# A change to a kernel

A Trainium2 kernel in raw Bass. Each change is traced through the code before it is run; then its result is given, and at the end why.

## The inputs

From the reference program:

~~~python
D_MODEL = 2048
BATCH = 1
SEQ = 256
DEPTH = 1
MLA_HEADS = 16
MLA_QK_DIM = 128
MLA_V_DIM = 128
MLA_Q_RANK = 512
MLA_KV_RANK = 256
IDX_HEADS = 16
IDX_DIM = 64
IDX_TOPK_MAX = 256
Q_BLOCK = 128
GLA_HEADS = 4
GLA_KEY_DIM = D_MODEL // 2
GLA_VAL_DIM = D_MODEL
GLA_GATE_RANK = 16
GLA_GATE_TAU = 16.0
GLA_CHUNK = 64
FFN_HIDDEN = -(-8 * D_MODEL // (3 * 256)) * 256
N_MIXERS = 2
DEEPNORM_ALPHA = (2 * DEPTH) ** 0.25
DEEPNORM_BETA = (8 * DEPTH) ** -0.25
NORM_EPS = 1e-5
kernel_name = "hybrid_dsa_gla_deepnorm"
_drawn_inputs = setup_inputs
def setup_inputs(seed: int = 0) -> dict:
    key = jax.random.key(seed)
    ks = iter(jax.random.split(key, 64))
    def nrm(shape, scale):
        return jax.random.normal(next(ks), shape, jnp.float32) * scale
    def gain(n):
        return 1.0 + nrm((n,), 0.02)
    D, F = D_MODEL, FFN_HIDDEN
    beta = DEEPNORM_BETA
    inp = {"x": nrm((BATCH, SEQ, D), 1.0)}
    inp["l0_w_in"] = nrm((D, MLA_Q_RANK + MLA_KV_RANK + IDX_DIM + IDX_HEADS), D ** -0.5)
    inp["l0_q_norm"] = gain(MLA_Q_RANK)
    inp["l0_kv_norm"] = gain(MLA_KV_RANK)
    inp["l0_w_uq"] = nrm((MLA_Q_RANK, MLA_HEADS * MLA_QK_DIM), MLA_Q_RANK ** -0.5)
    inp["l0_w_qidx"] = nrm((MLA_Q_RANK, IDX_HEADS * IDX_DIM), MLA_Q_RANK ** -0.5)
    inp["l0_w_uk"] = nrm((MLA_HEADS, MLA_QK_DIM, MLA_KV_RANK), MLA_KV_RANK ** -0.5)
    inp["l0_w_uv"] = nrm((MLA_HEADS, MLA_KV_RANK, MLA_V_DIM), MLA_KV_RANK ** -0.5)
    inp["l0_w_out"] = nrm((MLA_HEADS * MLA_V_DIM, D), beta * (MLA_HEADS * MLA_V_DIM) ** -0.5)
    inp["l0_ln1_g"] = gain(D)
    inp["l0_ln1_b"] = nrm((D,), 0.02)
    inp["l0_ffn_gate"] = nrm((D, F), D ** -0.5)
    inp["l0_ffn_up"] = nrm((D, F), D ** -0.5)
    inp["l0_ffn_down"] = nrm((F, D), beta * F ** -0.5)
    inp["l0_ln2_g"] = gain(D)
    inp["l0_ln2_b"] = nrm((D,), 0.02)
    inp["l1_w_in"] = nrm((D, 2 * GLA_KEY_DIM + 2 * GLA_VAL_DIM + GLA_GATE_RANK), D ** -0.5)
    inp["l1_w_gk_up"] = nrm((GLA_GATE_RANK, GLA_KEY_DIM), GLA_GATE_RANK ** -0.5)
    inp["l1_b_gk"] = nrm((GLA_KEY_DIM,), 0.1)
    inp["l1_head_norm"] = gain(GLA_VAL_DIM // GLA_HEADS)
    inp["l1_w_out"] = nrm((GLA_VAL_DIM, D), beta * GLA_VAL_DIM ** -0.5)
    inp["l1_ln1_g"] = gain(D)
    inp["l1_ln1_b"] = nrm((D,), 0.02)
    inp["l1_ffn_gate"] = nrm((D, F), D ** -0.5)
    inp["l1_ffn_up"] = nrm((D, F), D ** -0.5)
    inp["l1_ffn_down"] = nrm((F, D), beta * F ** -0.5)
    inp["l1_ln2_g"] = gain(D)
    inp["l1_ln2_b"] = nrm((D,), 0.02)
    return inp
def setup_inputs(seed=0):
    import zlib
    import numpy as np
    out = dict(_drawn_inputs(seed))
    spreads = {}
    factors = {'l0_q_norm': 5.219,
     'l0_kv_norm': 8.0,
     'l0_ln1_g': 2.674,
     'l0_ln1_b': 2.734,
     'l0_ln2_g': 2.791,
     'l0_ln2_b': 2.75}
    for name, (base, spread) in spreads.items():
        noise = np.random.default_rng([zlib.crc32(name.encode()), seed]).standard_normal(out[name].shape)
        drawn = base * np.exp(spread * noise) if base else spread * noise
        out[name] = __import__('jax').numpy.asarray(drawn.astype(out[name].dtype))
    for name, factor in factors.items():
        out[name] = (out[name] * factor).astype(out[name].dtype)
    return out
~~~

## The kernel

This version passes the check below. Parts that the changes do not touch are left out, as marked.

~~~python
from contextlib import ExitStack
import numpy as np
import concourse.bass as bass
from concourse import mybir
F32 = mybir.dt.float32
F32R = mybir.dt.float32r
ACT = mybir.ActivationFunctionType
ALU = mybir.AluOpType
AX = mybir.AxisListType
P = 128
D = 2048
S = 256
TOK = S // P
KD = D // P
Q_RANK = 512
KV_RANK = 256
IDX_DIM = 64
IDX_HEADS = 16
HEADS = 16
HD = 128
TOPK = min(256, S // 4)
FFN = 5632
KF = FFN // P
ALPHA = 2.0 ** 0.25
EPS = 1e-5
ATTN_SCALE = HD ** -0.5
IDX_SCALE = (IDX_HEADS ** -0.5) * (IDX_DIM ** -0.5)
W_IN = Q_RANK + KV_RANK + IDX_DIM + IDX_HEADS
KQ = Q_RANK // P
KV = KV_RANK // P
GH = 4
GROUPS = HEADS // GH
KEYS = S + P
MASKED = 1e30
NOT_CAUSAL = -3.0e38
TAKEN = -3.4e38
NOT_TAKEN = -3.2e38
RAW_ELEMS = 2048
HALF = RAW_ELEMS // 2
RING = 4
IN_COLS = S + W_IN
IN_SLOTS = 7
IN_RING = 3
IN_HELD = 6
IN_CUT = S + Q_RANK
TWO_PARTS = 4
IN_SPLITS = KD + TWO_PARTS
WARM = 5
TURN_AT = 2
TURN_OUT = (4, 5, 6, 7)
R_QIDX = IN_SPLITS // 2
R_GROUP = 12
R_OUT = R_GROUP + 2 * GROUPS
R_FFN = R_OUT + KD
R_DOWN = R_FFN + 2 * KF
POOL_NORM = HEADS - GH
EARLY = 6
TILE_AFTER = (6, 10)
PIECE_OF = {s: s + EARLY for s in range(4 * GROUPS - EARLY)}
MORE = range(2 * R_GROUP + 4, 2 * R_GROUP + 8)
SPLIT_OF = {s: 2 * R_GROUP + 10 + s for s in range(10)}
SPLIT_OF.update({13: 2 * R_OUT + 4, 15: 2 * R_OUT + 5, 17: 2 * R_OUT + 6, 18: 2 * R_OUT + 7})
RELU = 3
CHUNKS = D // 512
LAST_PARTS = ((0, 0, 512), (1, 0, 512), (2, 0, 256), (2, 256, 512))
GC = 512
COL_GROUPS = D // GC
OUT_K = HALF // GC
OUT_HALVES = KD // OUT_K
DOWN_K = (2, 1) * 4 + (2, 2) * 8
DOWN_BLOCKS = len(DOWN_K) // 2
DOWN_K0 = tuple(sum(DOWN_K[:h]) for h in range(len(DOWN_K)))
HELD = len(DOWN_K) - 2 * RING
M_PIECE = (1, 1, 2, 2)
M_PER_GROUP = sum(M_PIECE)
M_GROUP = 4
M_OUT = M_GROUP + GROUPS * M_PER_GROUP
M_DOWN = M_OUT + COL_GROUPS
def first_bank(s):
    g, j = divmod(s, 4)
    return M_GROUP + M_PER_GROUP * g + sum(M_PIECE[:j])
FC = 2 * P
TILES = FFN // FC
TILE_HALVES = KD // 2
GU_EARLY = 5
T1_CHUNKS = (2, 3, 0, 1)
T1_HALVES = (4, 5, 6, 7, 0, 1, 2, 3)
USED_FFN = KD - 1 + (OUT_HALVES - 1) * COL_GROUPS
USED_DOWN = USED_FFN + 3 + (TILE_HALVES - 1) * (TILES - 1)
AFTER_IN = {R_QIDX: IN_SPLITS - 3, R_QIDX + 1: IN_SPLITS - 2, R_QIDX + 2: IN_SPLITS, R_QIDX + 3: IN_SPLITS}
def in_parts(k):
    if k < TWO_PARTS:
        return (2 * k, 0, IN_CUT), (2 * k + 1, IN_CUT, IN_COLS)
    return ((k + TWO_PARTS, 0, IN_COLS),)
def fills(r):
    return (r - R_QIDX) // RING + 1
def layer_kernel(nc, a):
    ctx = ExitStack()
    with ctx:
        def sb(name, shape, dt=F32):
            return ctx.enter_context(nc.sbuf_tensor(name, shape, dt))
        def sem(name):
            return ctx.enter_context(nc.semaphore(name))
        raw = sb("raw", [P, RING, RAW_ELEMS])
        w_hi = sb("w_hi", [P, RING, HALF], F32R)
        w_lo = sb("w_lo", [P, RING, HALF], F32R)
        base_a = nc.sbuf_base
        act_t = sb("act_t", [P, KD, 2, S], F32R)
        base_r = nc.sbuf_base
        hid_t = sb("hid_t", [P, KF, 2, S], F32R)
        xn = sb("xn", [P, TOK, D])
        ident = sb("ident", [P, P])
        diag = sb("diag", [P, P])
        sig = sb("sig", [P, TOK, FC])
        hid = sb("hid", [P, TOK, FC])
        turned = sb("turned", [P, 2, S])
        stats = sb("stats", [P, TOK, COL_GROUPS * 6])
        small = sb("small", [P, 28])
        def at(base):
            offset = [base]
            def place(name, shape, dt=F32):
                t = nc.alloc_sbuf_tensor_at(name, shape, dt, offset=offset[0])
                offset[0] += int(np.prod(shape[1:])) * 4
                return t
            return place
        place = at(base_a)
        q_t = place("q_t", [P, 2, GH, S])
        k_t = place("k_t", [P, 2, GH, S])
        v_a = place("v_a", [P, 2, TOK, GH * HD])
        score = place("score", [P, KEYS])
        work = place("work", [P, KEYS])
        key_bias = place("key_bias", [P, KEYS])
        top8 = place("top8", [P, TOK, 8])
        place = at(base_a)
        in_hi = place("in_hi", [P, IN_RING, IN_COLS], F32R)
        in_lo = place("in_lo", [P, IN_RING, IN_COLS], F32R)
        place = at(base_r)
        held_hi = place("held_hi", [P, IN_HELD, IN_COLS], F32R)
        held_lo = place("held_lo", [P, IN_HELD, IN_COLS], F32R)
        place = at(base_a)
        out_hi = place("out_hi", [P, RING, HALF], F32R)
        out_lo = place("out_lo", [P, RING, HALF], F32R)
        place = at(base_r + HEADS * 2 * S * 4)
        gu_hi = place("gu_hi", [P, GU_EARLY, HALF], F32R)
        gu_lo = place("gu_lo", [P, GU_EARLY, HALF], F32R)
        place = at(base_r)
        down_hi = place("down_hi", [P, RING, HALF], F32R)
        down_lo = place("down_lo", [P, RING, HALF], F32R)
        place = at(base_r)
        o_t = place("o_t", [P, HEADS, 2, S], F32R)
        relu = place("relu", [P, RELU, KEYS])
        neg_s = place("neg_s", [P, 2, KEYS])
        prob = place("prob", [P, 3, KEYS])
        prob_t = place("prob_t", [P, 2, KEYS])
        v_b = place("v_b", [P, TOK, GH * HD])
        place = at(base_r)
        more_hi = place("more_hi", [P, 4, HALF], F32R)
        more_lo = place("more_lo", [P, 4, HALF], F32R)
        place = at(base_r + 2 * IN_HELD * IN_COLS * 4)
        PROJ = Q_RANK + KV_RANK + 2 * IDX_DIM + IDX_HEADS
        proj = place("proj", [P, TOK, PROJ])
        cq_t = place("cq_t", [P, KQ, 2, S], F32R)
        ckv_t = place("ckv_t", [P, KV, 2, S], F32R)
        kidx_t = place("kidx_t", [P, S])
        qidx_t = place("qidx_t", [P, IDX_HEADS * IDX_DIM // P, S])
        sq = place("sq", [P, Q_RANK])
        not_causal = place("not_causal", [P, KEYS])
        masked = place("masked", [P, P])
        rms_g = place("rms_g", [P, KQ + KV])
        ln1_rows = at(base_r + (KF * 2 * S - 2 * D) * 4)("ln1_rows", [P, 2, D])
        ln2_rows = at(base_a)("ln2_rows", [P, 2, D])
        ssq = small[:, 0:4]
        rms_v = small[:, 4:8]
        rstd4 = small[:, 8:12]
        rms_r = small[:, 24:28]
        mean_var = small[:, 12:16]
        ln_s = small[:, 18:20]
        ln_r = small[:, 20:22]
        table_in = sb("table_in", [P, 2])
        eps = sb("eps", [P, 1])
        row_min = sb("row_min", [P, 2, TOK])
        row_sum = sb("row_sum", [P, 2, TOK])
        row_inv = sb("row_inv", [P, 2, TOK])
        acc = ctx.enter_context(nc.psum_tensor("acc", [P, 4, 512], F32))
        tp = ctx.enter_context(nc.psum_tensor("tp", [P, 4, 512], F32))
        raw_full = [sem(f"raw_full{i}") for i in range(RING)]
        in_first = sem("in_first")
        in_full = [sem(f"in_full{i}") for i in range(IN_SLOTS)]
        warm_set = sem("warm_set")
        table_set = sem("table_set")
        rms_full = sem("rms_full")
        xn_full = sem("xn_full")
        ln1_rows_full = sem("ln1_rows_full")
        ln2_rows_full = sem("ln2_rows_full")
        out_done = sem("out_done")
        hi_done = sem("hi_done")
        lo_done = sem("lo_done")
        pe_used = sem("pe_used")
        ident_done = sem("ident_done")
        ssq_done = sem("ssq_done")
        rms_var = sem("rms_var")
# ... lines 202 to 235 left out
        aggr_done = sem("aggr_done")
        eps_set = sem("eps_set")
        sqrt_done = sem("sqrt_done")
        diag_done = sem("diag_done")
        shift_full = sem("shift_full")
        y_gained = sem("y_gained")
        rstd_done = sem("rstd_done")
        x1_scaled = sem("x1_scaled")
        x1_done = sem("x1_done")
# ... lines 245 to 247 left out
        out_begun = sem("out_begun")
        ffn_full = sem("ffn_full")
        ffn_sig = sem("ffn_sig")
        ffn_hid = sem("ffn_hid")
# ... lines 252 to 260 left out
        def flat(name):
            return a[name].rearrange("n p e -> (n p) e")
        w_out_rows, w_gu_rows, w_down_rows = flat("w_out"), flat("w_gu"), flat("w_down")
        def used_out(g, h):
            n = OUT_HALVES - 1
            return (pe_used, KD - 1 + n * g + h + 1) if h < n else (acc_full, M_OUT + g + 1)
        def used_ffn(i, h):
            n = TILE_HALVES - 1
            return (pe_used, USED_FFN + 3 + n * (i - 1) + h + 1) if h < n else (ffn_full, i + 1)
        def hid_of(i, x):
            tile = hid_flat[:, bass.ds(i * 4 * S, 4 * S)].rearrange("p (c x s) -> p c x s", c=2, x=2)
            return tile[:, :, x, :]
        def used_down(g, h):
            n = len(DOWN_K) - 1
            return (pe_used, USED_DOWN + n * g + h + 1) if h < n else (acc_full, M_DOWN + g + 1)
        def split_place(v):
            return (more_hi, more_lo) if v in MORE else (w_hi, w_lo)
        def before_split(v):
            if v < 2 * R_QIDX + RING or v in MORE:
                return None
            return used_static(v - RING if v - RING not in MORE else v - 2 * RING)
        values = (v_a[:, 0, :, :], v_a[:, 1, :, :], v_b)
        def used_static(v):
            if v < 2 * R_GROUP:
                return acc_full, v - 2 * R_QIDX + 1
            if v < 2 * R_OUT:
                return acc_full, first_bank(v - 2 * R_GROUP + 1)
            return used_out(*divmod(v - 2 * R_OUT, OUT_HALVES))
        @block.sync
        def _(sp):
            def load(r, slot, dst_elems, src):
                sp.wait_ge(lo_done, AFTER_IN.get(r, 2 * r - 6) if isinstance(r, int) else 2 * r - 6)
                sp.dma_start(raw[:, slot, 0:dst_elems], src).then_inc(raw_full[slot], 16)
            sp.dma_start(raw_in[:, 0, 0:IN_CUT], a["x_w"][0][:, 0:IN_CUT]).then_inc(in_first, 16)
            sp.dma_start(raw_in[:, 0, IN_CUT:IN_COLS], a["x_w"][0][:, IN_CUT:IN_COLS]).then_inc(in_full[0], 16)
            for k in range(1, KD):
                if k >= IN_SLOTS:
                    sp.wait_ge(lo_done, in_parts(k - IN_SLOTS)[-1][0] + 1)
                sp.dma_start(raw_in[:, k % IN_SLOTS, :], a["x_w"][k]).then_inc(in_full[k % IN_SLOTS], 16)
            def rows(dst, first, full):
                for n in range(2):
                    row = a["ln_rows"][first + n:first + n + 1, :].broadcast_to([P, D])
                    sp.dma_start(dst[:, n, :], row).then_inc(full, 16)
            for n in range(2):
                load(R_QIDX + n, (R_QIDX + n) % RING, RAW_ELEMS, a["w_qidx"][n])
            for g in range(GROUPS):
                r = R_GROUP + 2 * g
                load(r, r % RING, RAW_ELEMS, a["w_uq"][g])
                load(r + 1, (r + 1) % RING, RAW_ELEMS, a["w_ukv"][g])
                if g == 0:
                    sp.dma_start(xn[:], a["x"].rearrange("(t p) d -> p t d", p=P)).then_inc(xn_full, 16)
            with sp.Fori(0, COL_GROUPS) as g:
                for j in range(RING):
                    load(R_OUT + RING * g + j, j, RAW_ELEMS,
                         w_out_rows[bass.ds(g * P, P), j * RAW_ELEMS:(j + 1) * RAW_ELEMS])
            sp.wait_ge(pv_full, HEADS)
            rows(ln1_rows, 0, ln1_rows_full)
            with sp.Fori(0, TILES) as i:
                for j in range(RING):
                    load(R_FFN + RING * i + j, j, RAW_ELEMS,
                         w_gu_rows[bass.ds(i * P, P), j * RAW_ELEMS:(j + 1) * RAW_ELEMS])
            def load_down(g, b):
                k0, k1 = DOWN_K0[2 * b], DOWN_K0[2 * b] + DOWN_K[2 * b] + DOWN_K[2 * b + 1]
                load(R_DOWN + DOWN_BLOCKS * g + b, b % RING, (k1 - k0) * GC,
                     w_down_rows[bass.ds(g * P, P), k0 * GC:k1 * GC])
            for b in range(RING):
                load_down(0, b)
            sp.wait_ge(ffn_full, TILES)
            rows(ln2_rows, 2, ln2_rows_full)
            for b in range(RING, DOWN_BLOCKS):
                load_down(0, b)
            with sp.Fori(1, COL_GROUPS) as g:
                for b in range(DOWN_BLOCKS):
                    load_down(g, b)
            def store(n, t, c, c0=0, c1=512):
                sp.wait_ge(y_done, n)
                sp.dma_start(a["out"][t * P:(t + 1) * P, c * 512 + c0:c * 512 + c1],
                             xn[:, t, c * 512 + c0:c * 512 + c1]).then_inc(out_done, 16)
            for c in range(CHUNKS):
                store(c + 1, 0, c)
            store(CHUNKS + 1, 1, CHUNKS - 1)
            for n, (c, c0, c1) in enumerate(LAST_PARTS):
                store(CHUNKS + 2 + n, 1, c, c0, c1)
            sp.wait_ge(out_done, 16 * (CHUNKS + 1 + len(LAST_PARTS)))
        @block.scalar
        def _(act):
            def load_table(func):
                act.activation(table_in[:, 1:2], table_in[:, 0:1], func)
# ... lines 349 to 364 left out
            def hi_static(v):
                r, half = divmod(v, 2)
                if half == 0:
                    act.wait_ge(raw_full[r % RING], 16 * fills(r))
                if before_split(v) is not None:
                    act.wait_ge(*before_split(v))
                act.activation(split_place(v)[0][:, v % RING, :], raw[:, r % RING, half * HALF:(half + 1) * HALF],
                               ACT.Copy).then_inc(hi_done, 1)
            def take(m, dst):
                act.wait_ge(acc_full, m + 1)
                src = acc[:, m % 4, :]
                if len(dst.shape) == 3:
                    src = src.rearrange("p (n s) -> p n s", s=S)
                act.activation(dst, src, ACT.Copy).then_inc(taken, 1)
            def take_qidx(m):
                take(m, qidx_t[:, 2 * m:2 * m + 2, :])
            def take_piece(s):
                g, j = divmod(s, 4)
                m = first_bank(s)
                if j < 2:
                    take(m, q_t[:, g % 2, 2 * j:2 * j + 2, :])
                elif j == 2:
                    for n in range(2):
                        take(m + n, k_t[:, g % 2, 2 * n:2 * n + 2, :])
                else:
                    for t in range(TOK):
                        take(m + t, values[g % 3][:, t, :])
# ... lines 392 to 395 left out
            def square(n, src, width):
                if n > 0:
                    act.wait_ge(ssq_done, n)
                act.activation(sq[:, 0:width], src, ACT.Square,
                               accum_out=ssq[:, n:n + 1]).then_inc(ssq_done, 1)
            c_kv, c_idx = Q_RANK, Q_RANK + KV_RANK
            c_end = c_idx + 2 * IDX_DIM + IDX_HEADS
            def take_kv(t):
                act.wait_ge(in_kv_full, t + 1)
                act.activation(proj[:, t, c_kv:c_idx + IDX_DIM], acc[:, 2 * t + 1, 0:KV_RANK + IDX_DIM],
                               ACT.Copy).then_inc(proj_done, 1)
                act.activation(proj[:, t, c_idx + IDX_DIM:c_end], acc[:, 2 * t + 1, KV_RANK:W_IN - Q_RANK],
                               ACT.Copy).then_inc(proj_done, 1)
                act.wait_ge(proj_done, 2 * t + 1)
                square(TOK + t, proj[:, t, c_kv:c_idx], KV_RANK)
# ... lines 411 to 420 left out
            def c_hi_step(n):
                act.wait_ge(proj_t, n + 1)
                dst = cq_t[:, n, 0, :] if n < KQ else ckv_t[:, n - KQ, 0, :]
                act.activation(dst, tp[:, n % 4, (n // 4) * S:(n // 4 + 1) * S], ACT.Copy,
                               scale=rms_g[:, n:n + 1]).then_inc(c_hi, 1)
# ... lines 426 to 463 left out
            for s in range(HEADS + 4):
# ... lines 465 to 470 left out
                if s < HEADS:
                    for t in range(TOK):
                        act.wait_ge(min_done, 2 * s + t + 1)
                        cols = slice(0, P) if t == 0 else slice(P, KEYS)
                        act.activation(prob[:, s % 3, cols], neg_s[:, s % 2, cols], ACT.Exp, scale=-1.0,
                                       bias=row_min[:, s % 2, t:t + 1],
                                       accum_out=row_sum[:, s % 2, t:t + 1]).then_inc(exp_done, 1)
                if s in PIECE_OF:
                    take_piece(PIECE_OF[s])
                if s in SPLIT_OF:
                    hi_static(SPLIT_OF[s])
            def hi_loop(used, raw_count, half, slot, n=HALF, first=None):
                first = half * n if first is None else first
                if half == 0:
                    act.wait_ge(raw_full[slot], 16 * raw_count)
                act.wait_ge(*used)
                act.activation(w_hi[:, (2 * slot + half) % RING, 0:n], raw[:, slot, first:first + n],
                               ACT.Copy).then_inc(hi_done, 1)
            def out_half(h, g):
                hi_loop(used_out(g, h - 4) if h >= 4 else used_out(g - 1, h + 4), fills(R_OUT + h // 2) + g,
                        h % 2, h // 2)
            with act.Fori(1, COL_GROUPS - 1) as g:
                for h in range(OUT_HALVES):
                    out_half(h, g)
            def hi_static_to(dst, used, r, half):
                if half == 0:
                    act.wait_ge(raw_full[r % RING], 16 * fills(r))
                if used is not None:
                    act.wait_ge(*used)
                act.activation(dst, raw[:, r % RING, half * HALF:(half + 1) * HALF], ACT.Copy).then_inc(hi_done, 1)
            for h in range(OUT_HALVES):
                r = R_OUT + RING * (COL_GROUPS - 1) + h // 2
                if h < RING:
                    hi_static_to(out_hi[:, h, :], None, r, h % 2)
                else:
                    hi_static_to(w_hi[:, h - RING, :], used_out(COL_GROUPS - 2, h), r, h % 2)
            for j in range(GU_EARLY):
                hi_static_to(gu_hi[:, j, :], None, R_FFN + j // 2, j % 2)
            def sqrt_step(t, n):
                act.wait_ge(aggr_done, n)
                act.activation(ln_s[:, t:t + 1], mean_var[:, 2 * t + 1:2 * t + 2], ACT.Sqrt,
                               bias=eps[:]).then_inc(sqrt_done, 1)
            def turned_hi(t, n):
                c = T1_CHUNKS[n] if t == 1 else n
                act.wait_ge(xt_full, CHUNKS * t + n + 1)
                src = tp[:, c, :].rearrange("p (k s) -> p k s", s=P)
                act.activation(act_t[:, 4 * c:4 * c + 4, 0, t * P:(t + 1) * P], src, ACT.Copy).then_inc(xt_hi, 1)
            def late_hi(h):
                hi_static_to(w_hi[:, h % RING, :], used_out(COL_GROUPS - 1, h), R_FFN + h // 2, h % 2)
            act.wait_ge(eps_set, 1)
            load_table(ACT.Sqrt)
            sqrt_step(0, 1)
            turned_hi(0, 0)
            turned_hi(0, 1)
            turned_hi(0, 2)
            late_hi(5)
            turned_hi(0, 3)
            late_hi(6)
            late_hi(7)
            sqrt_step(1, 2)
            for n in range(CHUNKS):
                turned_hi(1, n)
            def silu_step(i, c):
                act.wait_ge(ffn_full, i + 1)
                act.activation(sig[:], acc[:, 2 * c:2 * c + 2, 0:FC], ACT.Silu).then_inc(ffn_sig, 1)
            def hid_hi(i):
                act.wait_ge(ffn_turned, i + 1)
                act.activation(hid_of(i, 0), turned[:], ACT.Copy).then_inc(ffn_hi, 1)
            def ffn_tile(i, c):
                for h in range(TILE_HALVES):
                    used = used_ffn(i - 1, h + RING) if h < RING else used_ffn(i, h - RING)
                    hi_loop(used, fills(R_FFN + h // 2) + i, h % 2, h // 2)
                    if h == 3:
                        silu_step(i - 1, 1 - c)
                    if h == 6:
                        hid_hi(i - 1)
            ffn_tile(1, 1)
            with act.Fori(1, TILES // 2) as i:
                ffn_tile(2 * i, 0)
                ffn_tile(2 * i + 1, 1)
            def down_half(h, g):
                n = len(DOWN_K)
                used = used_down(g, h - 4) if h >= 4 else \
                    used_ffn(TILES - 1, h + 4) if isinstance(g, int) and g == 0 else used_down(g - 1, h + n - 4)
                hi_loop(used, fills(R_DOWN + h // 2) + DOWN_BLOCKS // RING * g, h % 2, h // 2 % RING,
                        n=DOWN_K[h] * GC, first=h % 2 * HALF)
            for h in range(len(DOWN_K)):
                down_half(h, 0)
                if h == 3:
                    silu_step(TILES - 1, 1)
                if h == 6:
                    hid_hi(TILES - 1)
            with act.Fori(1, COL_GROUPS - 1) as g:
                for h in range(len(DOWN_K)):
# ... lines 565 to 578 left out
        def _(dve):
            dve.memset(sig[:], 0.0).then_inc(warm_set, 1)
            def lo_in(k):
                for v, c0, c1 in in_parts(k):
                    dve.wait_ge(hi_done, v + 1)
                    if k < KD - IN_HELD:
                        hi_, lo_ = in_hi[:, k % IN_RING, c0:c1], in_lo[:, k % IN_RING, c0:c1]
                    else:
                        n = k - KD + IN_HELD
                        hi_, lo_ = held_hi[:, n, c0:c1], held_lo[:, n, c0:c1]
                    dve.tensor_tensor(lo_, raw_in[:, k % IN_SLOTS, c0:c1], hi_, ALU.subtract).then_inc(lo_done, 1)
            def lo_static(v):
                r, half = divmod(v, 2)
                dve.wait_ge(hi_done, v + 1)
                dve.tensor_tensor(w_lo[:, v % RING, :], raw[:, r % RING, half * HALF:(half + 1) * HALF],
                                  w_hi[:, v % RING, :], ALU.subtract).then_inc(lo_done, 1)
# ... lines 595 to 598 left out
            def rms_chain(n, width):
                cols = slice(TOK * n, TOK * n + TOK)
                mean, root, inv = rstd4[:, cols], rms_v[:, cols], rms_r[:, cols]
                dve.wait_ge(ssq_done, TOK * n + TOK)
                dve.tensor_scalar(mean, ssq[:, cols], 1.0 / width, EPS, ALU.mult, ALU.add).then_inc(rms_var, 1)
                dve.wait_ge(rms_sqrt, n + 1)
                dve.reciprocal(inv, root).then_inc(rms_inv, 1)
                dve.wait_ge(rms_inv, 4 * n + 1)
                dve.tensor_tensor(root, inv, inv, ALU.mult).then_inc(rms_inv, 1)
                dve.wait_ge(rms_inv, 4 * n + 2)
                dve.scalar_tensor_tensor(out=root, in0=root, scalar=-0.5, in1=mean, op0=ALU.mult,
                                         op1=ALU.mult).then_inc(rms_inv, 1)
                dve.wait_ge(rms_inv, 4 * n + 3)
                dve.scalar_tensor_tensor(out=mean, in0=root, scalar=1.5, in1=inv, op0=ALU.add,
                                         op1=ALU.mult).then_inc(rms_inv, 1)
                dve.wait_ge(rms_inv, 4 * n + 4)
            def c_lo_step(n):
                dve.wait_ge(c_hi, n + 1)
                hi_, lo_ = (cq_t[:, n, 0, :], cq_t[:, n, 1, :]) if n < KQ else \
                    (ckv_t[:, n - KQ, 0, :], ckv_t[:, n - KQ, 1, :])
                dve.scalar_tensor_tensor(out=lo_, in0=tp[:, n % 4, (n // 4) * S:(n // 4 + 1) * S],
                                         scalar=rms_g[:, n:n + 1], in1=hi_, op0=ALU.mult,
                                         op1=ALU.subtract).then_inc(c_lo, 1)
            rms_chain(0, Q_RANK)
            dve.tensor_scalar(proj[:, 1, 0:Q_RANK], acc[:, 2, :], rstd4[:, 1:2], None,
                              ALU.mult).then_inc(proj_q1_done, 1)
            for n in range(KQ):
                c_lo_step(n)
# ... lines 627 to 660 left out
            dve.wait_ge(top_step, 4 * (TOPK // 8))
            dve.tensor_scalar(key_bias[:], work[:], NOT_TAKEN, MASKED, ALU.is_gt, ALU.mult).then_inc(bias_raw, 1)
            dve.wait_ge(bias_raw, 1)
            dve.wait_ge(mask_done, 2)
            dve.tensor_tensor(key_bias[:, 0:P], key_bias[:, 0:P], masked[:], ALU.max).then_inc(bias_done, 1)
            dve.wait_ge(bias_done, 1)
            for s in range(HEADS + 4):
# ... lines 668 to 695 left out
                if POOL_NORM < s <= HEADS:
                    dve.wait_ge(inv_done, s)
                    dve.wait_ge(prob_done, 2 * (s - 1))
                    for t, cols in blocks:
                        dve.tensor_scalar(prob[:, (s - 1) % 3, cols], prob[:, (s - 1) % 3, cols],
                                          row_inv[:, s % 2, t:t + 1], None, ALU.mult).then_inc(prob_done, 1)
            def lo_loop(v, half, slot, n=HALF, first=None):
                first = half * n if first is None else first
                dve.wait_ge(hi_done, v + 1)
                h = (2 * slot + half) % RING
                dve.tensor_tensor(w_lo[:, h, 0:n], raw[:, slot, first:first + n], w_hi[:, h, 0:n],
                                  ALU.subtract).then_inc(lo_done, 1)
            def residual(g, t, m0, n0):
                part = xn[:, t, g * GC:(g + 1) * GC]
                if t == 0:
                    dve.wait_ge(acc_t0_full, m0 - M_OUT + g + 1)
                else:
                    dve.wait_ge(acc_full, m0 + g + 1)
                dve.scalar_tensor_tensor(out=part, in0=part, scalar=ALPHA, in1=acc[:, 2 * (g % 2) + t, :],
                                         op0=ALU.mult, op1=ALU.add).then_inc(res_done, 1)
                dve.wait_ge(res_done, n0 + TOK * g + t + 1)
                dve.bn_stats(stats[:, t, 6 * g:6 * g + 6], part).then_inc(stat_done, 1)
            def lo_to(dst, src_hi, v, slot, half, n=HALF):
                dve.wait_ge(hi_done, v + 1)
                dve.tensor_tensor(dst, raw[:, slot, half * HALF:half * HALF + n], src_hi,
                                  ALU.subtract).then_inc(lo_done, 1)
# ... lines 722 to 734 left out
            dve.scalar_tensor_tensor(out=acc[:, 3, :], in0=xn[:, 1, 3 * GC:4 * GC], scalar=ALPHA, in1=acc[:, 3, :],
                                     op0=ALU.mult, op1=ALU.add).then_inc(res_done, 1)
            for j in range(GU_EARLY):
                lo_to(gu_lo[:, j, :], gu_hi[:, j, :], 2 * R_FFN + j, j // 2, j % 2)
            def row_var(t, n):
                dve.wait_ge(stat_done, TOK * COL_GROUPS * ((n + 1) // 2) - 1 + t)
                dve.bn_aggr(mean_var[:, 2 * t:2 * t + 2], stats[:, t, :]).then_inc(aggr_done, 1)
            def row_rstd(t, n):
                dve.wait_ge(sqrt_done, n)
                dve.reciprocal(ln_r[:, t:t + 1], ln_s[:, t:t + 1]).then_inc(rstd_done, 1)
                dve.wait_ge(rstd_done, n)
            def row_stats(t, n):
                row_var(t, n)
                row_rstd(t, n)
            def centre(t, c, rows_, scaled):
                part = xn[:, t, c * 512:(c + 1) * 512]
                src = acc[:, 3, :] if (t, c) == (1, 3) else part
                dve.scalar_tensor_tensor(out=part, in0=src, scalar=mean_var[:, 2 * t:2 * t + 1],
                                         in1=rows_[:, 0, c * 512:(c + 1) * 512], op0=ALU.subtract,
                                         op1=ALU.mult).then_inc(scaled, 1)
            def shift(t, c, rows_, scaled, done, n=None):
                part = xn[:, t, c * 512:(c + 1) * 512]
                dve.wait_ge(scaled, CHUNKS * t + (c if n is None else n) + 1)
                dve.scalar_tensor_tensor(out=part, in0=part, scalar=ln_r[:, t:t + 1],
                                         in1=rows_[:, 1, c * 512:(c + 1) * 512], op0=ALU.mult,
                                         op1=ALU.add).then_inc(done, 1)
            def normalize(t, rows_, scaled, done):
                for c in range(CHUNKS):
                    centre(t, c, rows_, scaled)
                    if c > 0:
                        shift(t, c - 1, rows_, scaled, done)
                shift(t, CHUNKS - 1, rows_, scaled, done)
            def turned_lo(t, n):
                c = T1_CHUNKS[n] if t == 1 else n
                dve.wait_ge(xt_hi, CHUNKS * t + n + 1)
                dve.tensor_tensor(act_t[:, 4 * c:4 * c + 4, 1, t * P:(t + 1) * P],
                                  tp[:, c, :].rearrange("p (k s) -> p k s", s=P),
                                  act_t[:, 4 * c:4 * c + 4, 0, t * P:(t + 1) * P], ALU.subtract).then_inc(xt_lo, 1)
            def late_lo(h):
                lo_loop(2 * R_FFN + h, h % 2, h // 2)
            def last_residual(n_acc, n_res):
                part = xn[:, 0, 3 * GC:4 * GC]
                dve.wait_ge(acc_t0_full, n_acc)
                dve.scalar_tensor_tensor(out=part, in0=part, scalar=ALPHA, in1=acc[:, 2, :], op0=ALU.mult,
                                         op1=ALU.add).then_inc(res_done, 1)
                dve.wait_ge(res_done, n_res)
                dve.bn_stats(stats[:, 0, 18:24], part).then_inc(stat_done, 1)
# ... lines 782 to 789 left out
            def centre_1(n):
                centre(1, T1_CHUNKS[n], ln1_rows, x1_scaled)
            def shift_1(n):
                shift(1, T1_CHUNKS[n], ln1_rows, x1_scaled, x1_done, n)
# ... lines 794 to 810 left out
            def gate_up(i, c):
                dve.wait_ge(ffn_sig, i + 1)
                dve.tensor_tensor(hid[:], sig[:], acc[:, 2 * c:2 * c + 2, FC:2 * FC], ALU.mult).then_inc(ffn_hid, 1)
            def turn_hid(i, to):
                if to[0] == 0:
                    dve.wait_ge(ffn_hid, i + 1)
                for b in to:
                    for n in range(4):
                        src = hid[32 * n:32 * n + 32, :, :].rearrange("p t (c f) -> p t c f", c=2)
                        dst = turned[32 * b:32 * b + 32, :, :].rearrange("p c (t s) -> p t c s", t=TOK)
                        last = dve.transpose(dst[:, :, :, 32 * n:32 * n + 32], src[:, :, :, 32 * b:32 * b + 32])
                if to[-1] == 3:
                    last.then_inc(ffn_turned, 1)
            def hid_lo(i):
                dve.wait_ge(ffn_hi, i + 1)
                dve.tensor_tensor(hid_of(i, 1), turned[:], hid_of(i, 0), ALU.subtract).then_inc(ffn_lo, 1)
            def ffn_tile(i, c):
                for h in range(TILE_HALVES):
                    lo_loop(2 * R_FFN + TILE_HALVES * i + h, h % 2, h // 2)
                    if h == 3:
                        gate_up(i - 1, 1 - c)
                        turn_hid(i - 1, (0, 1))
                    if h == 4:
                        turn_hid(i - 1, (2, 3))
                    if h == 6:
                        hid_lo(i - 1)
            ffn_tile(1, 1)
            with dve.Fori(1, TILES // 2) as i:
                ffn_tile(2 * i, 0)
                ffn_tile(2 * i + 1, 1)
            for g in range(COL_GROUPS):
                for h in range(len(DOWN_K)):
# ... lines 843 to 848 left out
                    if g == 0 and h == 3:
                        gate_up(TILES - 1, 1)
                        turn_hid(TILES - 1, (0, 1))
                    if g == 0 and h == 4:
                        turn_hid(TILES - 1, (2, 3))
                    if g == 0 and h == 6:
                        hid_lo(TILES - 1)
                    if g > 0 and h in (2, 4):
                        residual(g - 1, h // 2 - 1, M_DOWN, TOK * COL_GROUPS)
            dve.wait_ge(*used_down(COL_GROUPS - 1, HELD - 1))
            dve.scalar_tensor_tensor(out=acc[:, 3, :], in0=xn[:, 1, 3 * GC:4 * GC], scalar=ALPHA, in1=acc[:, 3, :],
                                     op0=ALU.mult, op1=ALU.add).then_inc(res_done, 1)
            dve.wait_ge(ln2_rows_full, 32)
            for c in range(CHUNKS - 1):
                part = xn[:, 1, c * 512:(c + 1) * 512]
                dve.tensor_tensor(part, part, ln2_rows[:, 0, c * 512:(c + 1) * 512], ALU.mult).then_inc(y_gained, 1)
            last_residual(M_DOWN - M_OUT + COL_GROUPS, 2 * TOK * COL_GROUPS)
            row_stats(0, 3)
            normalize(0, ln2_rows, y_scaled, y_done)
            dve.wait_ge(acc_full, M_DOWN + COL_GROUPS)
            dve.bn_stats(stats[:, 1, 18:24], acc[:, 3, :]).then_inc(stat_done, 1)
            row_stats(1, 4)
            dve.scalar_tensor_tensor(out=ln_s[:, 0:1], in0=mean_var[:, 2:3], scalar=-1.0, in1=ln_r[:, 1:2],
                                     op0=ALU.mult, op1=ALU.mult).then_inc(rstd_done, 1)
            dve.wait_ge(rstd_done, 5)
            dve.tensor_scalar(diag[:], ident[:], ln_s[:, 0:1], None, ALU.mult).then_inc(diag_done, 1)
            part = xn[:, 1, 3 * GC:4 * GC]
            dve.scalar_tensor_tensor(out=part, in0=acc[:, 3, :], scalar=mean_var[:, 2:3],
                                     in1=ln2_rows[:, 0, 3 * GC:4 * GC], op0=ALU.subtract,
                                     op1=ALU.mult).then_inc(y_scaled, 1)
            dve.wait_ge(y_scaled, CHUNKS + 1)
            dve.scalar_tensor_tensor(out=part, in0=part, scalar=ln_r[:, 1:2], in1=ln2_rows[:, 1, 3 * GC:4 * GC],
                                     op0=ALU.mult, op1=ALU.add).then_inc(y_done, 1)
            for c, c0, c1 in LAST_PARTS:
                part = xn[:, 1, c * 512 + c0:c * 512 + c1]
                dve.wait_ge(shift_full, c + 1)
                dve.scalar_tensor_tensor(out=part, in0=part, scalar=ln_r[:, 1:2], in1=tp[:, c, c0:c1], op0=ALU.mult,
                                         op1=ALU.add).then_inc(y_done, 1)
        @block.gpsimd
        def _(pool):
            pool.memset(table_in[:], 1.0).then_inc(table_set, 1)
            pool.memset(eps[:], EPS).then_inc(eps_set, 1)
            pool.memset(ident[:], 0.0).then_inc(ident_done, 1)
            pool.wait_ge(ident_done, 1)
            pool.affine_select(out=ident[:], in_=ident[:], compare_op=ALU.not_equal, fill=1.0, base=0,
                               pattern=[[-1, P]], channel_multiplier=1).then_inc(ident_done, 1)
            pool.wait_ge(hi_done, IN_SPLITS - IN_HELD)
            pool.dma_start(rms_g[:], a["rms_g_t"]).then_inc(rms_full, 16)
            blocks = ((0, slice(0, P), P), (1, slice(P, KEYS), S))
            pool.memset(not_causal[:], 0.0).then_inc(mask_set, 1)
            pool.memset(masked[:], 0.0).then_inc(mask_set, 1)
            pool.wait_ge(mask_set, 2)
            for t, cols, n in blocks:
                half_set = pool.affine_select(out=not_causal[:, cols], in_=not_causal[:, cols],
                                              compare_op=ALU.is_ge, fill=NOT_CAUSAL, base=t * P,
                                              pattern=[[-1, n]], channel_multiplier=1)
            half_set.then_inc(mask_done, 1)
            pool.affine_select(out=masked[:], in_=masked[:], compare_op=ALU.is_ge, fill=MASKED, base=0,
                               pattern=[[-1, P]], channel_multiplier=1).then_inc(mask_done, 1)
            def lo_pool(v):
                pool.wait_ge(hi_done, v + 1)
                pool.wait_ge(lo_done, v)
                w = v % RING
                pool.tensor_tensor(more_lo[:, w, :], raw[:, v // 2 % RING, v % 2 * HALF:(v % 2 + 1) * HALF],
                                   more_hi[:, w, :], ALU.subtract).then_inc(lo_done, 1)
            pool.wait_ge(score_step, 2 * IDX_HEADS)
            for v in MORE:
                lo_pool(v)
            for s in range(POOL_NORM):
                pool.wait_ge(inv_done, s + 1)
                for t, cols, n in blocks:
                    pool.tensor_scalar(prob[:, s % 3, cols], prob[:, s % 3, cols],
                                       row_inv[:, (s + 1) % 2, t:t + 1], None, ALU.mult).then_inc(prob_done, 1)
        @block.tensor
        def _(pe):
            pe.wait_ge(warm_set, 1)
            for _ in range(WARM):
                pe.matmul(tp[:, 0, 0:S], sig[:, 0, 0:P], sig[:, 1, :], start=True, stop=True)
            def in_product(k, t, b):
                c0, c1 = ((S, IN_CUT), (IN_CUT, IN_COLS))[b]
                tok = slice(t * P, (t + 1) * P)
                if k < KD - IN_HELD:
                    hi_, lo_ = in_hi[:, k % IN_RING, :], in_lo[:, k % IN_RING, :]
                else:
                    hi_, lo_ = held_hi[:, k - KD + IN_HELD, :], held_lo[:, k - KD + IN_HELD, :]
                for x, w in ((hi_, hi_), (hi_, lo_), (lo_, hi_)):
                    last = pe.matmul(acc[:, 2 * t + b, 0:c1 - c0], x[:, tok], w[:, c0:c1],
                                     start=(k == 0 and x is hi_ and w is hi_), stop=(k == KD - 1 and x is lo_))
                return last
            def in_wait(k, part):
                parts = in_parts(k)
                if part < len(parts):
                    pe.wait_ge(lo_done, parts[part][0] + 1)
            first_held = KD - IN_HELD
            for k in range(first_held):
# ... lines 944 to 959 left out
            def turn(t, tiles):
                for n in tiles:
                    last = pe.transpose(tp[:, n % 4, (n // 4) * S + t * P:(n // 4) * S + (t + 1) * P],
                                        proj[:, t, n * P:(n + 1) * P], ident[:])
                    if t == TOK - 1:
                        last.then_inc(proj_t, 1)
# ... lines 966 to 968 left out
            for k in range(first_held, KD):
                if k == first_held + TURN_AT:
                    pe.wait_ge(ident_done, 2)
                    pe.wait_ge(proj_q0_done, 1)
                    pe.wait_ge(proj_q1_done, 1)
# ... lines 974 to 1041 left out
            def product(bank0, t, lhs, k, parts, w, n, start, stop, resumed=False):
                for x, part in ((0, parts[0]), (0, parts[1]), (1, parts[0])):
                    last = pe.matmul(acc[:, bank0 + t, :], lhs[:, k, x, t * P:(t + 1) * P],
                                     part[:, w, n * GC:(n + 1) * GC],
                                     start=(start and x == 0 and part is parts[0]), stop=(stop and x == 1),
                                     skip_group_check=resumed)
                return last
            def wide(bank0, lhs, w, k_n, stop):
                def of(t, k, n):
                    return product(bank0, t, lhs, k, (w_hi, w_lo), w, n, k == 0, stop and (k, n) == k_n[-1])
# ... lines 1052 to 1117 left out
            def turn_in(t, n):
                c = T1_CHUNKS[n] if t == 1 else n
                pe.wait_ge(x1_done, CHUNKS * t + n + 1)
                if t == 1:
                    pe.wait_ge(xt_lo, c + 1)
                for b in range(4):
                    k = 4 * c + b
                    last = pe.transpose(tp[:, c, b * P:(b + 1) * P], xn[:, t, k * P:(k + 1) * P], ident[:])
                last.then_inc(xt_full, 1)
# ... lines 1127 to 1129 left out
                def half_of(t, h):
                    parts = (out_hi, out_lo) if h < RING else (w_hi, w_lo)
                    for n in range(OUT_K):
                        k = OUT_K * h + n
                        paused = t == 1 and h == 0 and n == OUT_K - 1
                        last = product(2 * (g % 2), t, o_t, k, parts, h % RING, n, k == 0, k == KD - 1 or paused,
                                       t == 1 and h > 0)
                    return last
# ... lines 1138 to 1152 left out
            every = ((0, 0), (0, 1), (1, 0))
            def gu_half(bank, t, h, products=every, first=None, last=None):
                early = first is not None and h < GU_EARLY
                parts, w = ((gu_hi, gu_lo), h) if early else ((w_hi, w_lo), h % RING)
                for n in range(2):
                    k = 2 * h + n
                    for x, part in products:
                        done = pe.matmul(acc[:, bank, :], act_t[:, k, x, t * P:(t + 1) * P],
                                         parts[part][:, w, n * GC:(n + 1) * GC],
                                         start=((h, n, x, part) == (first, 0, 0, 0)),
                                         stop=((h, n, x, part) == (last, 1) + products[-1]))
                return done
            def first_tile():
# ... lines 1166 to 1180 left out
                for n, h in enumerate(T1_HALVES):
# ... lines 1182 to 1186 left out
                    if n in (1, 3):
                        turn_in(1, 2 + n // 2)
                last.then_inc(ffn_full, 1)
            def ffn_tile(i, c):
                if not (isinstance(i, int) and i == 1):
                    pe.wait_ge(ffn_hid, i - 1)
                for h in range(TILE_HALVES):
                    pe.wait_ge(lo_done, 2 * R_FFN + TILE_HALVES * i + h + 1)
                    for n in range(2):
                        for t in range(TOK):
                            last = product(2 * c, t, act_t, 2 * h + n, (w_hi, w_lo), h % RING, n,
                                           (h, n) == (0, 0), (h, n) == (TILE_HALVES - 1, 1))
                    last.then_inc(*((pe_used, 1) if h < TILE_HALVES - 1 else (ffn_full, 1)))
            first_tile()
            ffn_tile(1, 1)
# ... lines 1202 to 1204 left out
            def down_half(g, h, tokens):
                parts = (down_hi, down_lo) if g == COL_GROUPS - 1 and h >= HELD + RING else (w_hi, w_lo)
                for n in range(DOWN_K[h]):
                    k = DOWN_K0[h] + n
                    for t in tokens:
                        paused = g == COL_GROUPS - 1 and t == 1 and h == HELD - 1 and n == DOWN_K[h] - 1
                        last = product(2 * (g % 2), t, hid_t, k, parts, h % RING, n, k == 0,
                                       k == KF - 1 or paused, g == COL_GROUPS - 1 and t == 1 and h >= HELD)
                return last
            def down_group(g):
                both = range(TOK)
                pe.wait_ge(res_done, TOK * (COL_GROUPS - 1 + g))
                pe.wait_ge(ffn_hid, TILES - 1 + g % 2)
                held = HELD if g == COL_GROUPS - 1 else len(DOWN_K) - 1
                for h in range(held):
                    pe.wait_ge(lo_done, 2 * R_DOWN + len(DOWN_K) * g + h + 1)
                    if g == 0 and h == 0:
                        pe.wait_ge(ffn_lo, TILES - 1)
                    down_half(g, h, both).then_inc(pe_used, 1)
                for t in both:
                    if g == COL_GROUPS - 1 and t == 1:
                        pe.wait_ge(res_done, 2 * TOK * COL_GROUPS - 1)
                    for h in range(held, len(DOWN_K)):
                        if t == 0:
                            pe.wait_ge(lo_done, 2 * R_DOWN + len(DOWN_K) * g + h + 1)
                        if g == 0:
                            pe.wait_ge(ffn_lo, TILES)
                        last = down_half(g, h, (t,))
                    last.then_inc(*((acc_t0_full, 1) if t == 0 else (acc_full, 1)))
# ... lines 1234 to 1236 left out
            for c in range(CHUNKS - 1):
                pe.matmul(tp[:, c, :], ident[:], ln2_rows[:, 1, c * 512:(c + 1) * 512], start=True, stop=False)
            pe.wait_ge(diag_done, 1)
            for c in range(CHUNKS - 1):
                pe.matmul(tp[:, c, :], diag[:], ln2_rows[:, 0, c * 512:(c + 1) * 512], start=False,
                          stop=True).then_inc(shift_full, 1)
_OUT = ((1, S, D), "float32")
def kernel(**inputs):
# ... lines 1245 to 1247 left out
    def k_tiles(m, cols):
        k, n = m.shape
        return m.reshape(k // P, P, n // cols, cols).transpose(2, 1, 0, 3).reshape(n // cols, P, -1)
# ... lines 1251 to 1269 left out
    for name, value in arrays.items():
        value = np.ascontiguousarray(value)
        feed["in_" + name] = value
        aps[name] = nc.dram_tensor("in_" + name, value.shape, mybir.dt.from_np(value.dtype),
                                   kind="ExternalInput").ap()
    aps["out"] = nc.dram_tensor("out_0", (S, D), F32, kind="ExternalOutput").ap()
# ... lines 1276 to 1279 left out
~~~

## The check

Each version is built for the chip and then run in the instruction-level simulator with its race detector on. The run must end, and the outputs must be finite and agree with the reference within bounds. A version can fail by a data race, a semaphore race, a deadlock, NaN or inf, wrong values, a read of memory that it has not written, or a refusal by the build. The simulator fills memory that was never written with NaN and refuses most reads of bytes that still belong to an earlier tile.

## Change 1, to the kernel above

~~~diff
--- before.py
+++ after.py
@@ -110,6 +110,7 @@
         hid_t = sb("hid_t", [P, KF, 2, S], F32R)
         xn = sb("xn", [P, TOK, D])
         ident = sb("ident", [P, P])
+        neg_ident = sb("neg_ident", [P, P])
         diag = sb("diag", [P, P])
         sig = sb("sig", [P, TOK, FC])
         hid = sb("hid", [P, TOK, FC])
@@ -868,10 +869,9 @@
             dve.wait_ge(acc_full, M_DOWN + COL_GROUPS)
             dve.bn_stats(stats[:, 1, 18:24], acc[:, 3, :]).then_inc(stat_done, 1)
             row_stats(1, 4)
-            dve.scalar_tensor_tensor(out=ln_s[:, 0:1], in0=mean_var[:, 2:3], scalar=-1.0, in1=ln_r[:, 1:2],
-                                     op0=ALU.mult, op1=ALU.mult).then_inc(rstd_done, 1)
-            dve.wait_ge(rstd_done, 5)
-            dve.tensor_scalar(diag[:], ident[:], ln_s[:, 0:1], None, ALU.mult).then_inc(diag_done, 1)
+            dve.wait_ge(ident_done, 4)
+            dve.tensor_scalar(diag[:], neg_ident[:], mean_var[:, 2:3], ln_r[:, 1:2], ALU.mult,
+                              ALU.mult).then_inc(diag_done, 1)
             part = xn[:, 1, 3 * GC:4 * GC]
             dve.scalar_tensor_tensor(out=part, in0=acc[:, 3, :], scalar=mean_var[:, 2:3],
                                      in1=ln2_rows[:, 0, 3 * GC:4 * GC], op0=ALU.subtract,
@@ -891,6 +891,10 @@
             pool.memset(ident[:], 0.0).then_inc(ident_done, 1)
             pool.wait_ge(ident_done, 1)
             pool.affine_select(out=ident[:], in_=ident[:], compare_op=ALU.not_equal, fill=1.0, base=0,
+                               pattern=[[-1, P]], channel_multiplier=1).then_inc(ident_done, 1)
+            pool.memset(neg_ident[:], 0.0).then_inc(ident_done, 1)
+            pool.wait_ge(ident_done, 3)
+            pool.affine_select(out=neg_ident[:], in_=neg_ident[:], compare_op=ALU.not_equal, fill=-1.0, base=0,
                                pattern=[[-1, P]], channel_multiplier=1).then_inc(ident_done, 1)
             pool.wait_ge(hi_done, IN_SPLITS - IN_HELD)
             pool.dma_start(rms_g[:], a["rms_g_t"]).then_inc(rms_full, 16)
~~~

### Trace

1. Hunks.
 - Hunk 1: a new SBUF tensor `neg_ident` [P, P] F32, 512 bytes per partition, after `ident`. It moves `diag` and everything allocated after it.
 - Hunk 2: on Vector, the product into `ln_s[:, 0:1]`, its `rstd_done` increment and `wait_ge(rstd_done, 5)` go. `wait_ge(ident_done, 4)` and a two-scalar `tensor_scalar` into `diag` come in, still incrementing `diag_done`.
 - Hunk 3: on Pool, a memset and an `affine_select` on `neg_ident` take `ident_done` from 2 to 4.

2. Does the new tensor fit? Bytes per partition:
 - `raw` 32768, `w_hi` and `w_lo` 16384 each: 65536.
 - `act_t` 32768: 98304. `hid_t` 44*2*256*4 = 90112: 188416. `xn` 16384: 204800.
 - `ident`, `neg_ident`, `diag` 1536: 206336.
 - `sig`, `hid`, `turned` 2048 each: 212480.
 - `stats` 192, `small` 112: 212784.
 - `table_in` 8, `eps` 4, three row tensors of 16: 212844.

 The Trainium skill's SBUF page gives 224 KiB less 16 KiB of descriptor scratch, about 208 KiB = 212992. That leaves 148 bytes. Rounding each tensor to 32 bytes adds 16+24+28+48 = 116, giving 212960, with 32 bytes left. It fits by the printed tensors. Any small allocation of the builder's own, or coarser rounding, is not visible, so a narrow risk stays.

3. Do the overlays shift onto something? `base_a` and `base_r` are taken before `neg_ident`, so they do not move. Apart from `ln1_rows`, the printed placement at `base_r` that reaches furthest starts at 52992 and adds 7296+8192+4096+1024+8192+2048+1536+512+24 = 32920, ending at 85912, under 90112. `ln1_rows` starts at 73728 and ends at 90112. None reaches `xn` or `neg_ident`.

4. Who writes `neg_ident` before it is read? Pool's memset covers [P, P] and increments to 3. `pool.wait_ge(ident_done, 3)` precedes the `affine_select`, which keeps zeros where the index difference is nonzero and fills -1.0 on the diagonal. Its completion brings 4. The Vector read sits behind `dve.wait_ge(ident_done, 4)`, so both the race and the unwritten read are excluded.

5. Can the memset of `neg_ident` raise the semaphore before `ident` is finished, so that `pe.wait_ge(ident_done, 2)` is met early? Increments 2 and 3 come from consecutive Pool instructions with no wait between them. The Trainium skill's GPSIMD page says each core finishes its share of N before starting N+1, and an instruction completes only when all eight cores are done. Instruction N+1 therefore cannot complete ahead of N, and value 2 belongs to the first `affine_select`. The memset writes other bytes, so its overlap is harmless. Other readers need only the value 2, and later increments leave a `ge` wait satisfied.

6. Could Pool stall? The added wait for 3 depends on Pool's own three preceding increments: 1, 2, 3. After it come the unchanged `hi_done` wait and the `rms_g` load. Nothing that feeds those three increments waits on a later engine.

7. Are the scalars ready? `row_stats(1, 4)` runs `row_var`, whose `bn_aggr` writes `mean_var[:, 2:4]` and increments `aggr_done`. The scalar engine's root is expected behind that count; its last call is left out. Vector waits `sqrt_done` 4, writes `ln_r[:, 1:2]`, then waits `rstd_done` 4. The reciprocal has therefore completed before the new instruction. `mean_var[:, 2:3]` was already read at this point by the removed product, with the same ordering.

8. Is the new operand form legal? Both scalars are [P, 1] F32 in SBUF, so they share a dtype as the Trainium skill's Vector page requires. There is one tensor input, and all starts are at partition 0.

9. What is the value? Before: `ident * (-mean * rstd)`. After: `(-1 * mean) * rstd` on the diagonal, zero elsewhere. This is the same to rounding. The matmul on `diag` still adds `-mean*rstd*gain` to the shift opened by `ident`.

10. Does the removed count strand a waiter? Printed `rstd_done` waits are for 3 and 4 through `row_rstd`, and the removed 5. `ln_s[:, 0:1]` has no later printed reader. PE waits on `diag_done` 1, which still arrives. Lines 1234 to 1236 and the scalar tail are left out and not guessed.

11. Weighing. Ordering, values and operand rules hold. The riskiest new access is Vector's read of `neg_ident`, closed by `dve.wait_ge(ident_done, 4)`. The remaining doubt is the 148-byte margin, which would end in a build refusal if hidden allocations exceed it. The forecast is a pass.

Verdict before the run: it passes the check (chance of passing: 66 in 100).

### Result

The version was refused by the build.

~~~text
AssertionError: ran out of SBUF while allocating tensor eps (dt.float32[128, 1]); need 4B, have 24B (base=229320, top=229344)
  line 1280, in kernel: layer_kernel(nc, aps)
  line 181, in layer_kernel: eps = sb("eps", [P, 1])
  line 101, in sb: return ctx.enter_context(nc.sbuf_tensor(name, shape, dt))
~~~

## Trying a fix

The message refuses `eps`: 4 bytes needed, 24 left between base 229320 and top 229344. Since 24 exceeds 4, the start is evidently rounded to 32 bytes, which gives 229344, the top itself. The printed tensors through `turned` total 212480; counting back from 229320 through `table_in`, `small` and `stats` puts the first at 16512. Step 2's budget thus lacked 128 bytes below and 32 at the top. `eps` and the three row tensors would end at 229456, 112 too far. The 512 bytes of `neg_ident = sb("neg_ident", [P, P])` set this off. A repair needs a -1 diagonal without new space. `diag` has no printed use before the Vector product, so Pool can prepare it there and Vector scale it in place. Increment 3 of `ident_done` also gets an explicit wait.

~~~diff
--- before.py
+++ after.py
@@ -111,5 +111,4 @@
         xn = sb("xn", [P, TOK, D])
         ident = sb("ident", [P, P])
-        neg_ident = sb("neg_ident", [P, P])
         diag = sb("diag", [P, P])
         sig = sb("sig", [P, TOK, FC])
@@ -871,5 +870,5 @@
             row_stats(1, 4)
             dve.wait_ge(ident_done, 4)
-            dve.tensor_scalar(diag[:], neg_ident[:], mean_var[:, 2:3], ln_r[:, 1:2], ALU.mult,
+            dve.tensor_scalar(diag[:], diag[:], mean_var[:, 2:3], ln_r[:, 1:2], ALU.mult,
                               ALU.mult).then_inc(diag_done, 1)
             part = xn[:, 1, 3 * GC:4 * GC]
@@ -893,7 +892,8 @@
             pool.affine_select(out=ident[:], in_=ident[:], compare_op=ALU.not_equal, fill=1.0, base=0,
                                pattern=[[-1, P]], channel_multiplier=1).then_inc(ident_done, 1)
-            pool.memset(neg_ident[:], 0.0).then_inc(ident_done, 1)
+            pool.wait_ge(ident_done, 2)
+            pool.memset(diag[:], 0.0).then_inc(ident_done, 1)
             pool.wait_ge(ident_done, 3)
-            pool.affine_select(out=neg_ident[:], in_=neg_ident[:], compare_op=ALU.not_equal, fill=-1.0, base=0,
+            pool.affine_select(out=diag[:], in_=diag[:], compare_op=ALU.not_equal, fill=-1.0, base=0,
                                pattern=[[-1, P]], channel_multiplier=1).then_inc(ident_done, 1)
             pool.wait_ge(hi_done, IN_SPLITS - IN_HELD)
~~~

The SBUF layout returns to that of the passing version. Pool's -1 diagonal reaches Vector through `wait_ge(ident_done, 4)`, input and output of the product coincide exactly, and PE still waits for `diag_done`. The wait for 2 orders increment 3 after the increments that earlier readers count, and depends only on Pool's own work. The remaining risk is a left-out use of `diag` or a left-out reader of the removed `ln_s` product; both look unlikely. Chance of passing: 90 in 100.

The patched version passed the check.

The run bears out the space cause: without the separate 512-byte tensor the build accepts the kernel, and the check passes with `diag` filled by Pool and scaled in place. The patch cures the fault and keeps the two-scalar product; it gives up a separate constant, since scaling overwrites the -1 diagonal. The added `pool.wait_ge(ident_done, 2)` was not tested alone, so its need is unproven. The patched version was not run on a chip.

## Why change 1 failed

The limit that decides the case is the allocator's own range, from the start of 16512, counted back from the message, to the message's top of 229344, which is 212832 bytes; the Trainium skill's SBUF page gives only about 208 KiB as usable. The padded need without `neg_ident` is 212448 bytes, so 384 bytes of that range were left, too few for its 512.

On a chip. The build refuses this version, so no program exists and nothing reaches a chip.

The trace in hindsight. Step 2 went wrong. Its sum of 212844 bytes and its padded 212960 are right for the printed tensors, but it set them against exactly 208 KiB and concluded "It fits by the printed tensors". It took an approximate usable size as the allocator's exact range, so that 32 spare bytes seemed enough.

Its own padded total, which already counted the small tensors after `table_in`, was the warning: the new tensor left almost no slack. The step named the right risk, and step 11 repeated it as the remaining doubt, yet both treated it as minor and the forecast stayed a pass. Step 11 also weighed the hidden allocations against the unpadded 148 bytes, although step 2's padding had left only 32.

Step 3, with the overlay end of 85912, and step 4, with the `ident_done` wait before the Vector read, hold on recounting. They concern overlap and ordering, and could not decide a version that the build refuses for space.

To carry over. When a change adds an SBUF tensor to a raw kernel that nearly fills the partition, pad each tensor's start and treat the documented usable size as approximate. A margin of tens of bytes then does not show that the tensor fits.
